# MLA attention scores: causal mask added by one float32r product over a reordered score row, with the mask constants relocated

A Trainium2 kernel in raw Bass, reviewed for correctness before it was run.

## The reference

~~~python
import jax, jax.numpy as jnp
from jax import lax
import numpy as np
import math
D_MODEL = 1024
BATCH = 1
SEQ = 256
DEPTH = 2
PLE_DIM = 256
N_MIXERS = 2
D_FF = 2816
FFN_HALF = 0.5
MLA_HEADS = 16
MLA_Q_RANK = 512
MLA_KV_RANK = 256
MLA_NOPE = 64
MLA_ROPE = 32
MLA_V = 64
ROPE_THETA = 10000.0
FOX_HEADS = 16
FOX_HEAD_DIM = 64
Q_BLOCK = 128
EPS = 1e-6
N_MLA_LAYERS = (DEPTH + N_MIXERS - 1) // N_MIXERS
N_FOX_LAYERS = DEPTH // N_MIXERS
def rms_norm(x, g):
    xf = x.astype(jnp.float32)
    y = xf * lax.rsqrt(jnp.mean(xf * xf, axis=-1, keepdims=True) + EPS)
    return (y * g.astype(jnp.float32)).astype(x.dtype)
def swiglu(x, w_in, w_out):
    gate, up = jnp.split(x @ w_in, 2, axis=-1)
    return (jax.nn.silu(gate) * up) @ w_out
def rope(x, pos):
    r = x.shape[-1]
    inv_freq = ROPE_THETA ** (-jnp.arange(0, r, 2, dtype=jnp.float32) / r)
    ang = pos.astype(jnp.float32)[:, :, None, None] * inv_freq
    cos = jnp.cos(ang).astype(x.dtype)
    sin = jnp.sin(ang).astype(x.dtype)
    x1, x2 = jnp.split(x, 2, axis=-1)
    return jnp.concatenate([x1 * cos - x2 * sin, x1 * sin + x2 * cos], axis=-1)
def block_causal_attention(q, k, v, decay=None):
    b, s, h, dk = q.shape
    dv = v.shape[-1]
    nb = s // Q_BLOCK
    scale = dk ** -0.5
    qb = q.reshape(b, nb, Q_BLOCK, h, dk).transpose(1, 0, 2, 3, 4)
    blk = jnp.arange(nb)
    k_pos = jnp.arange(s)
    c_k = None if decay is None else decay.transpose(0, 2, 1)
    def attend(qi, i, c_qi):
        logits = jnp.einsum('bqhd,bkhd->bhqk', qi, k).astype(jnp.float32) * scale
        if c_qi is not None:
            logits = logits + c_qi[:, :, :, None] - c_k[:, :, None, :]
        q_pos = i * Q_BLOCK + jnp.arange(Q_BLOCK)
        mask = k_pos[None, :] <= q_pos[:, None]
        logits = jnp.where(mask[None, None], logits, -jnp.inf)
        probs = jax.nn.softmax(logits, axis=-1)
        return jnp.einsum('bhqk,bkhd->bqhd', probs.astype(v.dtype), v)
    if decay is None:
        out = lax.map(lambda a: attend(a[0], a[1], None), (qb, blk))
    else:
        c_qb = decay.reshape(b, nb, Q_BLOCK, h).transpose(1, 0, 3, 2)
        out = lax.map(lambda a: attend(a[0], a[1], a[2]), (qb, blk, c_qb))
    return out.transpose(1, 0, 2, 3, 4).reshape(b, s, h, dv)
def mla_mixer(hn, pos, w_in, g_q_lat, w_uq, g_kv_lat, w_ukv, g_qn, g_kn, w_o):
    b, s, _ = hn.shape
    z = hn @ w_in
    c_q = z[..., :MLA_Q_RANK]
    c_kv = z[..., MLA_Q_RANK:MLA_Q_RANK + MLA_KV_RANK]
    k_pe = z[..., MLA_Q_RANK + MLA_KV_RANK:]
    q = (rms_norm(c_q, g_q_lat) @ w_uq).reshape(b, s, MLA_HEADS, MLA_NOPE + MLA_ROPE)
    kv = (rms_norm(c_kv, g_kv_lat) @ w_ukv).reshape(b, s, MLA_HEADS, MLA_NOPE + MLA_V)
    k_nope, v = kv[..., :MLA_NOPE], kv[..., MLA_NOPE:]
    k_pe_h = jnp.broadcast_to(k_pe[:, :, None, :], (b, s, MLA_HEADS, MLA_ROPE))
    k = jnp.concatenate([k_nope, k_pe_h], axis=-1)
    q = rms_norm(q, g_qn)
    k = rms_norm(k, g_kn)
    q = jnp.concatenate([q[..., :MLA_NOPE], rope(q[..., MLA_NOPE:], pos)], axis=-1)
    k = jnp.concatenate([k[..., :MLA_NOPE], rope(k[..., MLA_NOPE:], pos)], axis=-1)
    o = block_causal_attention(q, k, v)
    return o.reshape(b, s, MLA_HEADS * MLA_V) @ w_o
def fox_mixer(hn, w_in, b_f, g_qn, g_kn, w_o):
    b, s, _ = hn.shape
    hd = FOX_HEADS * FOX_HEAD_DIM
    z = hn @ w_in
    q = z[..., :hd].reshape(b, s, FOX_HEADS, FOX_HEAD_DIM)
    k = z[..., hd:2 * hd].reshape(b, s, FOX_HEADS, FOX_HEAD_DIM)
    v = z[..., 2 * hd:3 * hd].reshape(b, s, FOX_HEADS, FOX_HEAD_DIM)
    f_logit = z[..., 3 * hd:].astype(jnp.float32) + b_f.astype(jnp.float32)
    log_f = jax.nn.log_sigmoid(f_logit)
    decay = jnp.cumsum(log_f, axis=1)
    q = rms_norm(q, g_qn)
    k = rms_norm(k, g_kn)
    o = block_causal_attention(q, k, v, decay)
    return o.reshape(b, s, hd) @ w_o
def first_inputs(seed: int = 0) -> dict:
    key = jax.random.key(seed)
    ks = iter(jax.random.split(key, 40))
    def dense(shape, fan_in):
        return jax.random.normal(next(ks), shape, jnp.float32) * (fan_in ** -0.5)
    def gain(shape):
        return 1.0 + 0.1 * jax.random.normal(next(ks), shape, jnp.float32)
    x = jax.random.normal(next(ks), (BATCH, SEQ, D_MODEL), jnp.float32)
    p = jax.random.normal(next(ks), (DEPTH, BATCH, SEQ, PLE_DIM), jnp.float32)
    positions = jnp.broadcast_to(jnp.arange(SEQ, dtype=jnp.int32), (BATCH, SEQ))
    na, nf = N_MLA_LAYERS, N_FOX_LAYERS
    fox_in = 3 * FOX_HEADS * FOX_HEAD_DIM + FOX_HEADS
    return {
        "x": x,
        "p": p,
        "positions": positions,
        "g_ffn1": gain((DEPTH, D_MODEL)),
        "g_mix": gain((DEPTH, D_MODEL)),
        "g_ffn2": gain((DEPTH, D_MODEL)),
        "g_ple": gain((DEPTH, D_MODEL)),
        "ffn1_w_in": dense((DEPTH, D_MODEL, 2 * D_FF), D_MODEL),
        "ffn1_w_out": dense((DEPTH, D_FF, D_MODEL), D_FF),
        "ffn2_w_in": dense((DEPTH, D_MODEL, 2 * D_FF), D_MODEL),
        "ffn2_w_out": dense((DEPTH, D_FF, D_MODEL), D_FF),
        "ple_w_proj": dense((DEPTH, PLE_DIM, D_MODEL), PLE_DIM),
        "ple_w_gate": dense((DEPTH, D_MODEL, D_MODEL), D_MODEL),
        "mla_w_in": dense((na, D_MODEL, MLA_Q_RANK + MLA_KV_RANK + MLA_ROPE), D_MODEL),
        "mla_g_q_lat": gain((na, MLA_Q_RANK)),
        "mla_w_uq": dense((na, MLA_Q_RANK, MLA_HEADS * (MLA_NOPE + MLA_ROPE)), MLA_Q_RANK),
        "mla_g_kv_lat": gain((na, MLA_KV_RANK)),
        "mla_w_ukv": dense((na, MLA_KV_RANK, MLA_HEADS * (MLA_NOPE + MLA_V)), MLA_KV_RANK),
        "mla_g_qn": gain((na, MLA_NOPE + MLA_ROPE)),
        "mla_g_kn": gain((na, MLA_NOPE + MLA_ROPE)),
        "mla_w_o": dense((na, MLA_HEADS * MLA_V, D_MODEL), MLA_HEADS * MLA_V),
        "fox_w_in": dense((nf, D_MODEL, fox_in), D_MODEL),
        "fox_b_f": jax.random.uniform(next(ks), (nf, FOX_HEADS), jnp.float32, 1.0, 4.0),
        "fox_g_qn": gain((nf, FOX_HEAD_DIM)),
        "fox_g_kn": gain((nf, FOX_HEAD_DIM)),
        "fox_w_o": dense((nf, FOX_HEADS * FOX_HEAD_DIM, D_MODEL), FOX_HEADS * FOX_HEAD_DIM),
    }
def first_block(x, p, positions, g_ffn1, g_mix, g_ffn2, g_ple,
              ffn1_w_in, ffn1_w_out, ffn2_w_in, ffn2_w_out, ple_w_proj, ple_w_gate,
              mla_w_in, mla_g_q_lat, mla_w_uq, mla_g_kv_lat, mla_w_ukv,
              mla_g_qn, mla_g_kn, mla_w_o,
              fox_w_in, fox_b_f, fox_g_qn, fox_g_kn, fox_w_o):
    h = x
    for i in range(DEPTH):
        h = h + FFN_HALF * swiglu(rms_norm(h, g_ffn1[i]), ffn1_w_in[i], ffn1_w_out[i])
        hn = rms_norm(h, g_mix[i])
        j = i // N_MIXERS
        if i % N_MIXERS == 0:
            h = h + mla_mixer(hn, positions, mla_w_in[j], mla_g_q_lat[j], mla_w_uq[j],
                              mla_g_kv_lat[j], mla_w_ukv[j], mla_g_qn[j], mla_g_kn[j],
                              mla_w_o[j])
        else:
            h = h + fox_mixer(hn, fox_w_in[j], fox_b_f[j], fox_g_qn[j], fox_g_kn[j],
                              fox_w_o[j])
        h = h + FFN_HALF * swiglu(rms_norm(h, g_ffn2[i]), ffn2_w_in[i], ffn2_w_out[i])
        gate = jax.nn.sigmoid(rms_norm(h, g_ple[i]) @ ple_w_gate[i])
        h = h + gate * (p[i] @ ple_w_proj[i])
    return h
DEPTH_2 = 1
BRANCH_W = D_MODEL // 2
POOL_WINDOWS = (2, 4, 8, 16)
N_POOL_GROUPS = len(POOL_WINDOWS)
POOL_GROUP_W = BRANCH_W // N_POOL_GROUPS
DILATED_GROUPS = ((128, 1), (512, 4), (2048, 16))
N_ATT_GROUPS = len(DILATED_GROUPS)
HEAD_DIM = 64
HEADS_PER_GROUP = BRANCH_W // HEAD_DIM
N_ATT_HEADS = N_ATT_GROUPS * HEADS_PER_GROUP
QKV_W = N_ATT_HEADS * HEAD_DIM
NUM_BUCKETS = 32
MAX_DISTANCE = 1024
IN_W = 2 * BRANCH_W + 3 * QKV_W + BRANCH_W + 2 * D_MODEL
RMS_EPS = 1e-6
NEG_INF = -1e30
def _rmsnorm(x, g):
    xf = x.astype(jnp.float32)
    r = lax.rsqrt(jnp.mean(xf * xf, axis=-1, keepdims=True) + RMS_EPS)
    return (xf * r).astype(x.dtype) * g
def _t5_bucket(rel):
    nb = NUM_BUCKETS // 2
    ret = (rel > 0).astype(jnp.int32) * nb
    n = jnp.abs(rel)
    max_exact = nb // 2
    nf = jnp.maximum(n, 1).astype(jnp.float32)
    large = max_exact + (jnp.log(nf / max_exact) / math.log(MAX_DISTANCE / max_exact)
                         * (nb - max_exact)).astype(jnp.int32)
    large = jnp.minimum(large, nb - 1)
    return ret + jnp.where(n < max_exact, n, large)
def _multiscale_pool(u, w_pool, pool_scale):
    B, S, _ = u.shape
    ug = u.reshape(B, S, N_POOL_GROUPS, POOL_GROUP_W)
    cs = jnp.cumsum(ug.astype(jnp.float32), axis=1)
    cs = jnp.concatenate([jnp.zeros_like(cs[:, :1]), cs], axis=1)
    pos = jnp.arange(S, dtype=jnp.int32)[:, None]
    half = jnp.array([w // 2 for w in POOL_WINDOWS], dtype=jnp.int32)[None, :]
    lo = jnp.maximum(pos - half, 0)
    hi = jnp.minimum(pos + half - 1, S - 1)
    gidx = jnp.arange(N_POOL_GROUPS, dtype=jnp.int32)[None, :]
    win_sum = cs[:, hi + 1, gidx] - cs[:, lo, gidx]
    count = (hi - lo + 1).astype(jnp.float32)[None, :, :, None]
    pooled = (win_sum / count).astype(u.dtype) - ug
    mixed = jnp.einsum('bsgc,gcd->bsgd', pooled, w_pool)
    return mixed.reshape(B, S, BRANCH_W) * pool_scale
def _dilated_attention(q, k, v, rel_bias):
    B, S = q.shape[0], q.shape[1]
    n_blocks = S // Q_BLOCK
    scale = 1.0 / math.sqrt(HEAD_DIM)
    cfg = []
    for g, (window, dil) in enumerate(DILATED_GROUPS):
        n_side = window // (2 * dil)
        offs = jnp.arange(-n_side, n_side + 1, dtype=jnp.int32) * dil
        bias = rel_bias[_t5_bucket(offs)][:, g * HEADS_PER_GROUP:(g + 1) * HEADS_PER_GROUP]
        cfg.append((offs, bias.T.astype(jnp.float32), k[:, :, g], v[:, :, g]))
    def block(i):
        s0 = i * Q_BLOCK
        qpos = s0 + jnp.arange(Q_BLOCK, dtype=jnp.int32)
        qb = lax.dynamic_slice_in_dim(q, s0, Q_BLOCK, axis=1).astype(jnp.float32) * scale
        lses, outs = [], []
        for g, (offs, bias, kg_all, vg_all) in enumerate(cfg):
            nk = offs.shape[0]
            kpos = qpos[:, None] + offs[None, :]
            valid = (kpos >= 0) & (kpos < S)
            kidx = jnp.clip(kpos, 0, S - 1).reshape(-1)
            kg = jnp.take(kg_all, kidx, axis=1).reshape(B, Q_BLOCK, nk, HEADS_PER_GROUP, HEAD_DIM)
            vg = jnp.take(vg_all, kidx, axis=1).reshape(B, Q_BLOCK, nk, HEADS_PER_GROUP, HEAD_DIM)
            s = jnp.einsum('bqhd,bqkhd->bhqk', qb[:, :, g], kg.astype(jnp.float32))
            s = s + bias[None, :, None, :]
            s = jnp.where(valid[None, None], s, NEG_INF)
            lse = jax.nn.logsumexp(s, axis=-1)
            p = jnp.exp(s - lse[..., None])
            outs.append(jnp.einsum('bhqk,bqkhd->bqhd', p, vg.astype(jnp.float32)))
            lses.append(lse)
        wts = jax.nn.softmax(jnp.stack(lses, axis=0), axis=0)
        wts = jnp.transpose(wts, (0, 1, 3, 2))[..., None]
        out = jnp.sum(wts * jnp.stack(outs, axis=0), axis=0)
        return out.astype(q.dtype)
    o = lax.map(block, jnp.arange(n_blocks, dtype=jnp.int32))
    o = jnp.transpose(o, (1, 0, 2, 3, 4))
    return o.reshape(B, S, HEADS_PER_GROUP * HEAD_DIM)
def second_inputs(seed: int = 0) -> dict:
    key = jax.random.key(seed)
    ks = jax.random.split(key, 12)
    f32 = jnp.float32
    x = jax.random.normal(ks[0], (BATCH, SEQ, D_MODEL), f32)
    norm_gain = 1.0 + 0.05 * jax.random.normal(ks[1], (DEPTH_2, D_MODEL), f32)
    w_in = jax.random.normal(ks[2], (DEPTH_2, D_MODEL, IN_W), f32) * D_MODEL ** -0.5
    b_gate = 0.01 * jax.random.normal(ks[3], (DEPTH_2, 2, D_MODEL), f32)
    rel_bias = 0.5 * jax.random.normal(ks[4], (NUM_BUCKETS, N_ATT_HEADS), f32)
    w_pool = jax.random.normal(ks[5], (DEPTH_2, N_POOL_GROUPS, POOL_GROUP_W, POOL_GROUP_W), f32) * POOL_GROUP_W ** -0.5
    pool_scale = 1.0 + 0.1 * jax.random.normal(ks[6], (DEPTH_2, BRANCH_W), f32)
    w_proj_a = jax.random.normal(ks[7], (DEPTH_2, BRANCH_W, D_MODEL), f32) * BRANCH_W ** -0.5
    w_proj_b = jax.random.normal(ks[8], (DEPTH_2, BRANCH_W, D_MODEL), f32) * BRANCH_W ** -0.5
    w_out = jax.random.normal(ks[9], (DEPTH_2, D_MODEL, D_MODEL), f32) * D_MODEL ** -0.5
    final_gain = 1.0 + 0.05 * jax.random.normal(ks[10], (D_MODEL,), f32)
    return {"x": x, "norm_gain": norm_gain, "w_in": w_in, "b_gate": b_gate,
            "rel_bias": rel_bias, "w_pool": w_pool, "pool_scale": pool_scale,
            "w_proj_a": w_proj_a, "w_proj_b": w_proj_b, "w_out": w_out,
            "final_gain": final_gain}
def second_block(x, norm_gain, w_in, b_gate, rel_bias, w_pool, pool_scale,
              w_proj_a, w_proj_b, w_out, final_gain):
    B, S, D = x.shape
    splits = np.cumsum([BRANCH_W, BRANCH_W, QKV_W, QKV_W, QKV_W, BRANCH_W]).tolist()
    for l in range(DEPTH_2):
        h = _rmsnorm(x, norm_gain[l])
        z = h @ w_in[l]
        a_in, a_gate, q, k, v, b_gp, g_logits = jnp.split(z, splits, axis=-1)
        y_a = (_multiscale_pool(a_in, w_pool[l], pool_scale[l]) * jax.nn.silu(a_gate)) @ w_proj_a[l]
        shp = (B, S, N_ATT_GROUPS, HEADS_PER_GROUP, HEAD_DIM)
        att = _dilated_attention(q.reshape(shp), k.reshape(shp), v.reshape(shp), rel_bias)
        y_b = (att * jax.nn.silu(b_gp)) @ w_proj_b[l]
        gates = jax.nn.sigmoid(g_logits.reshape(B, S, 2, D) + b_gate[l])
        merged = gates[:, :, 0] * y_a + gates[:, :, 1] * y_b
        x = x + merged @ w_out[l]
    return _rmsnorm(x, final_gain)
def setup_inputs(seed=0):
    out = dict(first_inputs(seed))
    for name, value in second_inputs(seed + 1).items():
        if name != "x":
            out[name + "_2"] = value
    return out
def reference(
    x, p, positions, g_ffn1, g_mix, g_ffn2, g_ple, ffn1_w_in, ffn1_w_out, ffn2_w_in, ffn2_w_out,
    ple_w_proj, ple_w_gate, mla_w_in, mla_g_q_lat, mla_w_uq, mla_g_kv_lat, mla_w_ukv, mla_g_qn,
    mla_g_kn, mla_w_o, fox_w_in, fox_b_f, fox_g_qn, fox_g_kn, fox_w_o, norm_gain_2, w_in_2,
    b_gate_2, rel_bias_2, w_pool_2, pool_scale_2, w_proj_a_2, w_proj_b_2, w_out_2, final_gain_2,
):
    x = first_block(
        x, p, positions, g_ffn1, g_mix, g_ffn2, g_ple, ffn1_w_in, ffn1_w_out, ffn2_w_in,
        ffn2_w_out, ple_w_proj, ple_w_gate, mla_w_in, mla_g_q_lat, mla_w_uq, mla_g_kv_lat,
        mla_w_ukv, mla_g_qn, mla_g_kn, mla_w_o, fox_w_in, fox_b_f, fox_g_qn, fox_g_kn, fox_w_o,
    )
    return second_block(
        x, norm_gain_2, w_in_2, b_gate_2, rel_bias_2, w_pool_2, pool_scale_2, w_proj_a_2,
        w_proj_b_2, w_out_2, final_gain_2,
    )
_drawn_inputs = setup_inputs
def setup_inputs(seed=0):
    import zlib
    import numpy as np
    out = dict(_drawn_inputs(seed))
    spreads = {}
    factors = {'mla_g_q_lat': 3.292,
     'mla_g_qn': 3.404,
     'mla_g_kn': 3.43,
     'fox_g_qn': 3.068,
     'fox_g_kn': 2.706,
     'norm_gain_2': 3.971,
     'b_gate_2': 28.701,
     'rel_bias_2': 4.641,
     'pool_scale_2': 3.137}
    for name, (base, spread) in spreads.items():
        noise = np.random.default_rng([zlib.crc32(name.encode()), seed]).standard_normal(out[name].shape)
        drawn = base * np.exp(spread * noise) if base else spread * noise
        out[name] = __import__('jax').numpy.asarray(drawn.astype(out[name].dtype))
    for name, factor in factors.items():
        out[name] = (out[name] * factor).astype(out[name].dtype)
    return out
~~~

## The kernel before

This version passed the check below.

Parts that the change does not touch are left out, as marked.

~~~python
from contextlib import ExitStack
import numpy as np
import concourse.bass as bass
from concourse import mybir
F32 = mybir.dt.float32
F32R = mybir.dt.float32r
BF16 = mybir.dt.bfloat16
I32 = mybir.dt.int32
ALU = mybir.AluOpType
ACT = mybir.ActivationFunctionType
AX = mybir.AxisListType.X
P = 128
S = 256
NT = S // P
D = 1024
DK = D // P
FF = 2816
FCH = FF // 256
PLE = 256
H = 16
QR, KVR, ROPE, NOPE = 512, 256, 32, 64
DQ = NOPE + ROPE
LAT = QR + KVR + ROPE
HD = 64
G3, H8 = 3, 8
NH2 = G3 * H8
EPS = 1e-6
RING = 4
GC = 2048
NEG = -1.0e30
DILATED = ((128, 1), (512, 4), (2048, 16))
POOL_WINDOWS = (2, 4, 8, 16)
G_LAYER, G_QLAT, G_KVLAT, G_NORM2, G_POOL = 32, 64, 68, 70, 78
NORM_GAIN = [0, 8, 16, 24, 32, 40, 48, 56, G_NORM2]
# ... lines 35 to 40 left out
RES, RUN = 4, 64
UNITS = [(0, n) for n in range(4)] + [(1, n) for n in range(2)] + [(2, n) for n in range(2)]
NU = len(UNITS)
U_FILLS = (2 * NU, 2 * NU, 2 * NU, NU)
U_FIRST = 6
WIN_IN = [16 * sum(8 if UNITS[j][0] == 0 else 4 for j in range(i % 2, i + 1, 2)) for i in range(NU)]
B2_COMBINE = U_FIRST + 2 * NU + 2
NRUN = 7 + 2
TAB = NRUN * 128
def plan():
    sizes = {
# ... lines 52 to 57 left out
        "ple": (5, 4, (0, 0, 0, 0), (0, 0, 0, 0)),
        "b2": (40, 26, tuple([n + 2 * (b == 3) for b, n in enumerate(U_FILLS)]),
               tuple([n + 2 * (b == 3) for b, n in enumerate(U_FILLS)])),
    }
    order = [("n0", "norm"), ("f0", "ffn_t"), ("n1", "norm"), ("mla", "mla"), ("n2", "norm"),
# ... lines 63 to 75 left out
PLAN, NGROUPS = plan()
QUAD = 32
BATCHES = ((0, 3), (3, 6), (6, 9), (9, 11))
BATCH_PART = {3: (0, 0, 5), 4: (0, 5, 10), 5: (0, 10, 16), 6: (1, 0, 5), 7: (1, 5, 10), 8: (1, 10, 16),
              9: (2, 0, 5), 10: (2, 5, 10), 11: (2, 10, 16), 12: (3, 0, 4), 13: (3, 4, 8), 14: (3, 8, 12), 15: (3, 12, 16)}
EARLY_A = 2
# ... lines 82 to 84 left out
HEADS = heads_at()
TABLE_AT = (2, 4, 6)
S_FILL = 10
OT_READS = tuple(HEADS["mla"][1][b] + H for b in range(4))
OT_FILLS = tuple(HEADS["mla"][0][b] + (H // 2, H // 2, H, H)[b] for b in range(4))
SHARE_FILLS = (2, 2, 1, 1)
B2_END = tuple(HEADS["b2"][1][b] + U_FILLS[b] + SHARE_FILLS[b] for b in range(4))
PAIRS = H // 2
MLA_KV, MLA_Q = (4, 7), (5, 6, 8, 9)
MLA_KV_FILL, MLA_Q_FILL = (2, 6), (4, 5, 8, 9)
FOX_CHUNKS = [0, 2, 4, 1, 3, 5]
FOX_AT = {(7, 0): 0, (8, 0): 1, (8, 1): 2, (10, 0): 3, (10, 1): 4, (12, 0): 5, (12, 1): 6}
FOX_REST = 7
FOX_BLOCKS = ((0, 0), (1, 1), (1, 0))
FOX_SPLITS = (8, 10, 12, 16)
# ... lines 100 to 103 left out
def build(nc, I, out):
    with ExitStack() as ctx:
        def sem(name):
            return ctx.enter_context(nc.semaphore(name))
        top = [0]
        def sb(name, shape, dt=F32):
            n = int(np.prod(shape[1:])) * (2 if dt == BF16 else 4)
            t = nc.alloc_sbuf_tensor_at(name, list(shape), dt, offset=BASE + top[0])
            top[0] += (n + 31) // 32 * 32
            return t
        BASE = (nc.sbuf_base + 63) // 64 * 64
        raw = sb("raw", [P, RING, GC])
        wh = sb("wh", [P, RING, GC], F32R)
        wl = sb("wl", [P, RING, GC], F32R)
        h = sb("h", [P, NT, D])
        hn = sb("hn", [P, NT, D])
        x_at = top[0]
        xh = sb("xh", [P, DK, S], F32R)
        xl = sb("xl", [P, DK, S], F32R)
        ident = sb("ident", [P, P])
        tri = sb("tri", [P, P])
        ones = sb("ones", [P, P])
        identb = sb("identb", [P, P], BF16)
        nidentb = sb("nidentb", [P, P], BF16)
        causal = sb("causal", [P, 2 * P], BF16)
        gains = sb("gains", [P, 82])
        headg = sb("headg", [P, 4])
        tab = sb("tab", [P, 2, NT, 4, 16])
        ssq = sb("ssq", [P, NT])
        ssqh = sb("ssqh", [P, 2])
        rstd = sb("rstd", [P, NT])
        rstdp = sb("rstdp", [P, NT])
        mhalf = sb("mhalf", [P, 32])
        lss = sb("lss", [P, 2, NT])
        lrs = sb("lrs", [P, 2, NT])
        kss = sb("kss", [P, NT])
        hss = sb("hss", [P, 4, H])
        hrs = sb("hrs", [P, 4, H])
        nmx = sb("nmx", [P, NT, NH2])
        rs = sb("rs", [P, NT, NH2])
        rin = sb("rin", [P, NT, NH2])
        bf = sb("bf", [P, H])
        mxp = sb("mxp", [P, 2, NT])
        fl = sb("fl", [P, 3, NT, H])
        XB = (BASE + top[0] + 127) // 128 * 128
        def region():
            at = [0]
            def x(name, shape, dt=F32, offset=None):
                n = int(np.prod(shape[1:])) * (2 if dt == BF16 else 4)
                o = at[0] if offset is None else offset
                at[0] = max(at[0], o + (n + 31) // 32 * 32)
                return nc.alloc_sbuf_tensor_at(name, list(shape), dt, offset=XB + o)
            return x
# ... lines 157 to 167 left out
        x = region()
        qn = x("qn", [P, NT, H * DQ])
        kn = x("kn", [P, NT, H * DQ])
        vn = x("vn", [P, NT, H * HD])
        lat = x("lat", [P, NT, QR + KVR])
        o_l = NT * (H * DQ * 2 + H * HD + QR + KVR) * 4
        lh = x("lh", [P, 6, S], F32R)
        ll = x("ll", [P, 6, S], F32R)
        qkT = x("qkT", [P, 2, 2 * S], offset=o_l)
        probs = x("probs", [P, 2, 3 * P], offset=o_l + 4 * 1024)
        pT = x("pT", [P, 2, 3 * P], offset=o_l + 7 * 1024)
        sqb = x("sqb", [P, 2, H * DQ], offset=o_l + 12 * 1024)
        rt = x("rt", [P, 4, H, 16])
        kpe = x("kpe", [P, NT, ROPE])
        kpr = x("kpr", [P, NT, ROPE])
        x = region()
        x("below", [P, 1], offset=2 * (2 * FCH * S * 4) + 2 * NT * 256 * 4 + 2 * NT * 768 * 4 - 32)
        causal_f = x("causal_f", [P, P])
        onehot = x("onehot", [33, TAB])
        rb = x("rb", [33, NH2])
        tsb = x("tsb", [H8, TAB], offset=2 * (2 * FCH * S * 4) + 2 * NT * 256 * 4)
        hraw = x("hraw", [P, 4])
        rgain = x("rgain", [P, 2, ROPE])
        freq = x("freq", [P, 16])
        posi = x("posi", [P, NT], I32)
        posf = x("posf", [P, NT])
        ang = x("ang", [P, NT, 16])
        turns = x("turns", [P, NT, 16])
        rc = x("rc", [P, 2, NT, 16])
        wrap = x("wrap", [P, NT, 16])
        cs = x("cs", [P, 2, NT, 16])
        x = region()
        qf = x("qf", [P, NT, D])
        kf = x("kf", [P, NT, D])
        vf = x("vf", [P, NT, D])
        decay = x("decay", [P, NT, H, P])
        oh = x("oh", [P, DK, S], F32R)
# ... lines 205 to 249 left out
        acc_t = ctx.enter_context(nc.psum_tensor("acc", [P, NT, 2, 512], F32))
        M = ctx.enter_context(nc.psum_tensor("misc", [P, 4, 512], F32))
        scratch = nc.dram_tensor("bias_by_offset", (H8, NRUN, RUN, 128), F32, kind="Internal")
        compact = nc.dram_tensor("bias_table", (H8, TAB), F32, kind="Internal")
        decay_d = nc.dram_tensor("decay_rows", (NT, H, P), F32, kind="Internal")
        h_d = nc.dram_tensor("h_by_token", (S, D), F32, kind="Internal")
# ... lines 256 to 473 left out
        BY_FEATURES = [(t, k) for k in range(DK) for t in range(NT)]
        SMALL = 10
        TURN_AT = {"n1": 4}
        FIRST_SILU = {"f0": 0, "f1": 1, "f2": 2, "f3": 3}
        OH = {"mla": 0, "fox": 2, "b2": 2 + PAIRS}
        @block.tensor
        def _(pe):
# ... lines 481 to 534 left out
            def wide_first(g, q, ah_, al_):
# ... lines 536 to 544 left out
                mm.then_inc(w_used, 1)
            def wide_stage(g0, q, ah_, al_, kts, k_first=0, x_wait=None, between=None, tiled=False,
                           by_half=None):
                if not tiled:
# ... lines 549 to 551 left out
                for t in range(NT):
# ... lines 553 to 555 left out
                    for j in range(last + 1):
                        if t == 0 and j != by_half:
                            wait_group(g0 + j)
                        wide_tile(g0 + j, q, t, ah_, al_, k_first + 2 * j, j == 0, j == last,
                                  between if t and j == last else None, x_wait)
            def turn(b, cols, src, rows=P, m=ident):
                return pe.transpose(M[0:rows, b, cols], src, m[:, :])
            def turn_rows(name, t, rows=h, opened=None):
# ... lines 564 to 613 left out
            def ffn(name, nname, r, after, r_after, with_p=None):
# ... lines 615 to 629 left out
                for c in range(FCH):
# ... lines 631 to 634 left out
                    else:
                        for t in range(NT):
                            wide_tile(g + c, q, t, ah, al, 2 * c, False, c == FCH - 1,
                                      turn_h(after, r_after) if t and c == FCH - 1 else None)
                    if c == 0:
# ... lines 640 to 647 left out
                    if g0 == 0 and c in TABLE_AT:
# ... lines 649 to 651 left out
                        for n in range(2 if j == 2 else 1):
                            h0, c0, w = ((0, 0, 448), (0, 448, 448), (H8 * (1 + n), 896 + 128 * n, 128))[j]
                            mm = pe.matmul(M[0:H8, 3, 128 * n:128 * n + w], rb[:, h0:h0 + H8], onehot[:, c0:c0 + w],
                                           start=True, stop=True)
                        mm.then_inc(m_ready[3], 1)
            def heads(ready):
                base = HEADS["mla"][1]
                sq = PLAN["mla"][1] + S_FILL
                def turned(i):
                    ready(i)
                    tb, tn = i % 2, i // 2
                    open_m(tb, base[tb] + 2 * tn)
                    for t in range(NT):
                        turn(tb, slice(t * P, (t + 1) * P), qn[:, t, i * DQ:(i + 1) * DQ], DQ)
                    for t in range(NT):
                        mm = turn(tb, slice(S + t * P, S + (t + 1) * P), kn[:, t, i * DQ:(i + 1) * DQ], DQ)
                    mm.then_inc(m_ready[tb], 1)
                def scores(j, turn_first=None):
                    tb, tn = j % 2, j // 2
                    pe.wait_ge(m_read[tb], base[tb] + 2 * tn + 2)
                    s = j % 2
                    qT, kT = qkT[0:DQ, s, 0:S], qkT[0:DQ, s, S:2 * S]
                    open_acc(sq + j)
                    if j >= 5 and j % 2:
                        turn_first((j - 5) // 2)
                    sc = acc(sq + j, 1)
                    pe.matmul(sc[:, 0:P], qT[:, 0:P], kT[:, 0:P], start=True, stop=False)
                    pe.matmul(sc[:, 0:P], identb[:, :], causal[:, P:2 * P], start=False, stop=True)
                    pe.matmul(sc[:, P:3 * P], qT[:, P:S], kT, start=True, stop=False)
                    pe.matmul(sc[:, 2 * P:3 * P], identb[:, :], causal[:, P:2 * P],
                              start=False, stop=True).then_inc(acc_ready, 1)
                def probabilities(j):
                    pe.wait_ge(acc_read[(sq + j) % 2], acc_reads(sq + j))
                    open_m(2, base[2] + j)
                    for n in range(3):
                        mm = turn(2, slice(n * P, (n + 1) * P), probs[:, j % 2, n * P:(n + 1) * P])
                    mm.then_inc(m_ready[2], 1)
                def values(j):
                    pe.wait_ge(m_read[2], base[2] + j + 1)
                    open_m(3, base[3] + j)
                    blocks = [[(0, 0)], [(1, 0), (2, 1)]]
                    for t in range(NT):
                        for n, (col, kt) in enumerate(blocks[t]):
                            mm = pe.matmul(M[:, 3, t * HD:(t + 1) * HD], pT[:, j % 2, col * P:(col + 1) * P],
                                           vn[:, kt, j * HD:(j + 1) * HD],
                                           start=n == 0, stop=n == len(blocks[t]) - 1)
                    mm.then_inc(m_ready[3], 1)
                def step(i, turn_first, first_products):
                    if i < H:
                        turned(i)
                    if 0 <= i - 1 < H:
                        scores(i - 1, turn_first)
                    if 7 <= i <= H + 1:
                        first_products((i - 7) // 2, (i - 7) % 2)
                    if 0 <= i - 2 < H:
                        probabilities(i - 2)
                    if 0 <= i - 3 < H:
                        values(i - 3)
                def begin():
# ... lines 711 to 738 left out
            def turn_first(k):
# ... lines 740 to 742 left out
                pe.transpose(acc(PLAN["mla"][1] + S_FILL + 2 * k + 5, 1)[:, 3 * P:4 * P], hn[:, 0, k * P:(k + 1) * P],
                             ident[:, :])
            def first_products(k, part):
                q = PLAN["mla"][1]
# ... lines 747 to 749 left out
                for n in range(2):
                    s, w = o_slot(k, n)
                    dst = acc(q + 10 + H + n, 0)
                    if part == 0:
                        o_weights(k, n)
                        if k == 0:
                            pe.wait_ge(acc_read[(q + 8 + n) % 2], acc_reads(q + 8 + n))
                        pe.matmul(dst, hi, wh[:, s, w], start=k == 0, stop=False)
                    if part == n:
                        pe.matmul(dst, hi, wl[:, s, w], start=False, stop=False)
                if part == 0:
                    return
# ... lines 762 to 765 left out
                for n in range(2):
                    s, w = o_slot(k, n)
                    mm = pe.matmul(acc(q + 10 + H + n, 0), lo, wh[:, s, w], start=False, stop=k == DK - 1)
                    if k == DK - 1:
                        mm.then_inc(acc_ready, 1)
            def turn_behind(b, blocks):
                k = blocks[-1][1]
                pe.wait_ge(m_read[3], HEADS["mla"][1][3] + 2 * k + 2)
                open_m(b, OT_READS[b])
                for n, (t, k) in enumerate(blocks):
                    mm = turn(b, slice(n * P, n * P + P), hn[:, t, k * P:(k + 1) * P])
                mm.then_inc(m_ready[b], 1)
            def second_high(k):
# ... lines 779 to 785 left out
                for n in range(2):
                    o_weights(k, n)
                    s, w = o_slot(k, n)
                    if k == 0:
                        open_acc(fill + n)
                    pe.matmul(acc(fill + n, 1), xh[:, k, P:S], wh[:, s, w], start=k == 0, stop=False)
                    pe.matmul(acc(fill + n, 1), xh[:, k, P:S], wl[:, s, w], start=False, stop=False)
            def second_low(k):
                if k == 6:
# ... lines 795 to 847 left out
            for c in range(2):
                keys_values(c)
                for n in (2 * c, 2 * c + 1):
                    open_acc(q + MLA_Q_FILL[n])
                    wait_group(g + MLA_Q[n])
                    tall_group(g + MLA_Q[n], q + MLA_Q_FILL[n], lh, ll, 0, 4, 4 * DQ, True, True,
                               None if n else lambda t, k: pe.wait_ge(m_read[k // 2], r[k // 2] + 1))
            def mla_ready(i):
# ... lines 856 to 886 left out
            def ple(name, nname, r, after, r_after):
# ... lines 888 to 890 left out
                def gate_wait(t, k):
# ... lines 892 to 898 left out
                    ready(t, k)
                wide_stage(g, q, xh, xl, DK, 0, gate_wait, None, True, 2)
                wait_group(g + 4)
                pe.wait_ge(m_read[2], fr + 1)
# ... lines 903 to 920 left out
            def even(i):
                if i < PAIRS:
                    fill = q + fox_fill(1 if i < PAIRS // 2 else 4)
                    if i % (PAIRS // 2) == 0:
                        pe.wait_ge(acc_read[fill % 2], acc_reads(fill))
                    for b, src in enumerate((qf, kf)):
                        open_m(b, hr[b] + 2 * i)
                        for t in range(NT):
# ... lines 929 to 931 left out
                if 0 <= j < PAIRS:
# ... lines 933 to 935 left out
                    pe.wait_ge(m_read[2], hr[2] + 2 * j + 1)
                    pe.wait_ge(m_read[3], hr[3] + j + 1)
                    for lane in range(2):
                        rows, d = slice(lane * HD, (lane + 1) * HD), (2 * j + lane) * HD
                        pe.matmul(M[rows, 2, 0:S], vf[:, 0, d:d + HD],
                                  pTf[:, lane, :].rearrange("p (n q) -> p n q", n=3)[:, 0:3:2, :],
                                  start=True, stop=False)
                    for lane in range(2):
                        rows, d = slice(lane * HD, (lane + 1) * HD), (2 * j + lane) * HD
                        mm = pe.matmul(M[rows, 2, P:S], vf[:, 1, d:d + HD], pTf[:, lane, P:2 * P],
                                       start=False, stop=True)
                    mm.then_inc(m_ready[2], 1)
            def odd(i, between=None):
                if i < PAIRS:
                    for b in range(2):
                        pe.wait_ge(m_read[b], hr[b] + 2 * i + 1)
                    for lane in range(2):
                        pe.matmul(M[:, lane, 0:S], nidentb[:, :],
                                  causal[:, P:2 * P].unsqueeze(1).to_broadcast([P, NT, P]), start=True, stop=False)
                    for n, (t, kt) in enumerate(FOX_BLOCKS):
                        for lane in range(2):
                            rows = slice(lane * HD, (lane + 1) * HD)
                            mm = pe.matmul(M[:, lane, n * P:(n + 1) * P], qTf[rows, t * P:(t + 1) * P],
                                           kTf[rows, kt * P:(kt + 1) * P], start=t != kt, stop=n > 0)
                            if n == 2:
                                mm.then_inc(m_ready[lane], 1)
                if between:
                    between()
                j = i - 1
                if 0 <= j < PAIRS:
                    for lane in (1, 0):
                        pe.wait_ge(lane_ready[lane], j + 1)
                        open_m(2 + lane, hr[2 + lane] + (2 - lane) * j)
                        for n in range(3):
                            mm = turn(2 + lane, slice(n * P, (n + 1) * P), prf[:, j % 2, lane, n * P:(n + 1) * P])
                        mm.then_inc(m_ready[2 + lane], 1)
            def attend(at):
# ... lines 973 to 979 left out
            for k in range(DK):
                w = slice(k * H, (k + 1) * H)
                mm = pe.matmul(acc(q + 1, 0)[0:H, 0:S], wh[:, s, w], xh[:, k, :], start=k == 0, stop=False)
                if k == DK - 1:
                    mm.then_inc(acc_ready, 1)
                pe.matmul(acc(q + 1, 0)[0:H, 0:S], wh[:, s, w], xl[:, k, :], start=False, stop=False)
                mm = pe.matmul(acc(q + 1, 0)[0:H, 0:S], wl[:, s, w], xh[:, k, :], start=False, stop=k == DK - 1)
            mm.then_inc(w_used, 1)
            for n in range(1, 6):
                fill = q + fox_fill(n)
                open_acc(fill)
                for k in range(2):
                    w = fox_group(n) + k
                    wait_group(g + w)
                    for half in range(2):
# ... lines 995 to 1005 left out
                        if (w, half) == (3, 0):
                            pe.wait_ge(acc_read[(q + 1) % 2], acc_reads(q + 1))
                            open_m(3, r[3])
                            for t in range(NT):
                                mm = pe.transpose(M[:, 3, t * H:(t + 1) * H], flT[:, t * P:(t + 1) * P],
                                                  ident[0:H, 0:H])
                            mm.then_inc(m_ready[3], 1)
                        if (w, half) == (4, 1):
                            pe.wait_ge(forget_in, 2)
                            open_m(3, r[3] + 1)
                            pe.matmul(M[:, 3, 0:H], tri[:, :], fl[:, 2, 0, :], start=True, stop=True)
                            pe.matmul(M[:, 3, H:2 * H], ones[:, :], fl[:, 2, 0, :], start=True, stop=False)
                            pe.matmul(M[:, 3, H:2 * H], tri[:, :], fl[:, 2, 1, :], start=False,
                                      stop=True).then_inc(m_ready[3], 1)
                        if (w, half) == (5, 0):
                            open_m(3, r[3] + 2)
# ... lines 1022 to 1215 left out
            wide_stage(g + 34, q + B2_PB, ybh, ybl, 4, 0,
                       lambda t, k: pe.wait_ge(yb_done, 2) if t + k == 0 else None, lambda: turn_merged(0), True)
            def merged_wait(t, k):
                if t == 0 and k == 4:
# ... lines 1220 to 1232 left out
        def _(act):
            act.dma_start(ident[:, :], I["c_mats"][0]).then_inc(ident_in, 16)
            act.dma_start(gains[:, :], I["gains"]).then_inc(gains_in, 16)
            done = [2]
# ... lines 1237 to 1274 left out
            def round_x(name, r, t, k):
# ... lines 1276 to 1282 left out
                act.activation(x_cols(xh, r, k, t), turned(r, k, t), ACT.Copy,
                               scale=gains[:, c:c + 1]).then_inc(xh_done, 1)
            def norm(name, r, before=None, gate=False):
                for t in range(NT):
                    for k in range(DK):
# ... lines 1288 to 1409 left out
            queries(2)
            square_keys(1)
            act.activation(rs[:, 0, 0:1], gains[:, 0:1], ACT.Exp)
            queries(3)
            def heads():
                f, _ = HEADS["mla"]
                sq = PLAN["mla"][1] + S_FILL
                def copy_queries(i):
                    tb, tn = i % 2, i // 2
                    act.wait_ge(m_ready[tb], f[tb] + tn + 1)
                    if i >= 2:
                        act.wait_ge(acc_ready, sq + i - 1)
                    act.activation(qkT[0:DQ, i % 2, 0:S], M[0:DQ, tb, 0:S], ACT.Copy,
                                   scale=headg[0:DQ, 0:1]).then_inc(m_read[tb], 1)
                def exponentials(j):
                    act.wait_ge(max_done, j + 1)
                    if j >= 2:
                        act.wait_ge(m_ready[2], f[2] + j - 1)
                    for t, (a, b) in enumerate(((0, P), (P, 3 * P))):
                        act.activation(probs[:, j % 2, a:b], acc(sq + j, 1)[:, a:b], ACT.Exp,
                                       bias=nmx[:, t, j:j + 1], scale=hrs[:, t, j:j + 1],
                                       accum_out=rs[:, t, j:j + 1]).then_inc(acc_read[(sq + j) % 2], 1)
                def step(i, round_first):
                    if i < H:
                        copy_queries(i)
                    if 0 <= i - 1 < H:
                        exponentials(i - 1)
                    if i % 2 == 0:
                        round_first(i // 2 - 3)
                def begin():
                    for i in range(3):
                        copy_queries(i)
                    exponentials(0)
                    copy_queries(3)
                    exponentials(1)
                    copy_queries(4)
                    exponentials(2)
# ... lines 1447 to 1476 left out
            def ple(name, nname, r, after, r_after):
                g, q, _, _ = PLAN[name]
                def sigmoids(t):
                    for n in range(2):
                        tile_ready(act, q + n, t, g + 3)
                        act.activation(gate[:, t, 512 * n:512 * n + 512], acc(q + n, t), ACT.Sigmoid,
                                       scale=scaled(r, t)).then_inc(acc_read[(q + n) % 2], 1)
                norm(nname, r, lambda t: split_to(g + 4), True)
                for t in range(NT):
                    squares(r, t)
# ... lines 1487 to 1489 left out
                if after != "n8":
                    norm(after, r_after)
                    return
                for n, (t, k) in enumerate(BY_FEATURES):
                    round_x(after, r_after, t, k)
                    if n in (8, 9):
# ... lines 1496 to 1502 left out
            def even(i):
# ... lines 1504 to 1506 left out
                if 0 <= i - 1 < PAIRS:
                    j = i - 1
                    act.wait_ge(rin_done, H + j + 1)
                    for t, (a, b) in enumerate(((0, P), (P, 3 * P))):
                        part = prf[:, j % 2, 1, a:b]
                        e = act.activation(part, part, ACT.Copy, scale=rin[:, t, 2 * j + 1:2 * j + 2])
# ... lines 1513 to 1517 left out
            def odd(i):
# ... lines 1519 to 1522 left out
                if i < PAIRS:
                    for lane in range(2):
                        act.wait_ge(m_read[lane], hr[lane] + 2 * i + 2)
                        for t, (a, b) in enumerate(((0, P), (P, 3 * P))):
                            part = prf[:, i % 2, lane, a:b]
                            e = act.activation(part, part, ACT.Exp, scale=-1.0, bias=nmx[:, t, 2 * i + lane:2 * i + lane + 1],
# ... lines 1529 to 1675 left out
        def _(dve):
# ... lines 1677 to 1710 left out
            def split_to(n):
                for g in range(done[0], min(n, NGROUPS)):
                    split(g)
                done[0] = max(done[0], min(n, NGROUPS))
            def split_halves():
                g = done[0]
# ... lines 1717 to 1730 left out
            def rest(name, r, t):
                for k in range(DK):
                    if r + t == 0 and k != 1:
                        piece(max(k - 1, 0))
                    rest_x(name, r, t, k, DK * t + k)
            def scaled(r, t):
# ... lines 1737 to 1740 left out
            def angles_reduced():
# ... lines 1742 to 1754 left out
                for part in (c1, c2, c3):
                    link(dve.scalar_tensor_tensor(ang[:, :, :], turns[:, :, :], -part, ang[:, :, :],
                                                  ALU.mult, ALU.add))
                link(dve.tensor_scalar(rc[:, 0, :, :], ang[:, :, :], float(np.pi / 2), None, ALU.add))
                link(dve.tensor_scalar(wrap[:, :, :], rc[:, 0, :, :], float(np.pi), -2.0 * float(np.pi),
                                       ALU.is_gt, ALU.mult))
                link(dve.tensor_tensor(rc[:, 0, :, :], rc[:, 0, :, :], wrap[:, :, :], ALU.add))
                lim = float(np.nextafter(np.float32(np.pi), np.float32(0)))
                link(dve.tensor_scalar(rc[:, 0, :, :], rc[:, 0, :, :], lim, -lim, ALU.min, ALU.max))
                dve.tensor_scalar(rc[:, 1, :, :], ang[:, :, :], lim, -lim, ALU.min, ALU.max).then_inc(angles, 1)
            def head_constants():
                dve.memset(headg[:, 1:4], 1.0).then_inc(v_step, 1)
                link(dve.memset(headg[:, 0:1], DQ ** -0.5))
                steps[0] += 1
                dve.wait_ge(v_step, steps[0])
                for n, scale in enumerate((DQ ** -0.5, 1.0, -HD ** -0.5, 1.0)):
                    rows = HD if n < 2 else P
                    link(dve.tensor_scalar(headg[0:rows, n:n + 1], hraw[0:rows, n:n + 1], scale, None, ALU.mult))
                link(dve.tensor_copy(identb[:, :], ident[:, :]))
                link(dve.tensor_scalar(nidentb[:, :], ident[:, :], -1.0, None, ALU.mult))
                dve.memset(causal[:, 0:P], 0.0)
                link(dve.tensor_copy(causal[:, P:2 * P], causal_f[:, :]))
                link(dve.memset(rb[32:33, :], NEG))
            def rope_tables():
                dve.wait_ge(sines, 1)
                for n in range(2):
                    for t in range(NT):
                        for c, (half, fn) in enumerate(((0, 0), (1, 1), (0, 1), (1, 0))):
                            link(dve.tensor_tensor(tab[:, n, t, c, :], rgain[:, n, 16 * half:16 * half + 16],
                                                   cs[:, fn, t, :], ALU.mult))
                dve.tensor_copy(mxp[:, 0, :], posf[:, :]).then_inc(const_ready, 1)
            def residual(q, g, scale, t):
                for n in range(2):
                    tile_ready(dve, q + n, t, g)
                    part = h[:, t, 512 * n:512 * n + 512]
                    dve.scalar_tensor_tensor(part, acc(q + n, t), scale, part, ALU.mult, ALU.add)\
                       .then_inc(acc_read[(q + n) % 2], 1)
            def next_norm(name, r, q, g, scale, more=1):
                if name == "n1":
                    at = TURN_AT[name]
# ... lines 1795 to 1890 left out
            def rotate(eng, x1, x2, table, tmp, ln):
                for n, (x, c) in enumerate(((x1, 0), (x2, 1), (x1, 2), (x2, 3))):
                    ln(eng.tensor_tensor(tmp[n], x, table[c], ALU.mult))
                ln(eng.tensor_tensor(x1, tmp[0], tmp[1], ALU.subtract))
# ... lines 1895 to 1905 left out
            def sum_keys(c, t):
                dve.wait_ge(heads_sq, 2 * NT * c + t + 1)
                o = hss[:, 2 + t, 8 * c:8 * c + 8]
                link(dve.tensor_reduce(o, heads3(sqb[:, t, 1024 * c:1024 * c + 512], NOPE), AX, ALU.add))
                dve.tensor_scalar(o, o, kss[:, t:t + 1], None, ALU.add).then_inc(heads_ss, 1)
            def sum_queries(c, t):
                dve.wait_ge(heads_sq, 2 * NT * c + NT + t + 1)
                dve.tensor_reduce(hss[:, t, 8 * c:8 * c + 8], heads3(sqb[:, t, 768 * c:768 * c + 768], DQ),
                                  AX, ALU.add).then_inc(heads_ss, 1)
            def scale_keys(c, t):
                dve.wait_ge(heads_rstd, 2 * NT * c + t + 1)
                kv = heads3(kn[:, t, :], DQ)[:, 8 * c:8 * c + 8]
                by = hrs[:, 2 + t, 8 * c:8 * c + 8].unsqueeze(2)
                dve.tensor_tensor(kv[:, :, 0:NOPE], kv[:, :, 0:NOPE], by.to_broadcast([P, 8, NOPE]), ALU.mult)
                dve.tensor_tensor(kv[:, :, NOPE:DQ], kpe[:, t, :].unsqueeze(1).to_broadcast([P, 8, ROPE]),
                                  by.to_broadcast([P, 8, ROPE]), ALU.mult).then_inc(heads_ready, 1)
            def keys_values(c, n):
                fill = q + MLA_KV_FILL[c] + n
# ... lines 1924 to 1955 left out
            queries(2)
            split_to(g + 11)
            queries(3)
            def heads():
                f, r = HEADS["mla"]
                sq = PLAN["mla"][1] + S_FILL
                def copy_keys(i):
                    tb, tn = i % 2, i // 2
                    dve.wait_ge(m_ready[tb], f[tb] + tn + 1)
                    if i >= 2:
                        dve.wait_ge(acc_ready, sq + i - 1)
                    dve.wait_ge(m_read[tb], r[tb] + 2 * tn + 1)
                    dve.tensor_scalar(qkT[0:DQ, i % 2, S:2 * S], M[0:DQ, tb, S:2 * S],
                                      headg[0:DQ, 1:2], None, ALU.mult).then_inc(m_read[tb], 1)
                def maxima(j):
                    dve.wait_ge(acc_ready, sq + j + 1)
                    sc = acc(sq + j, 1)
                    mx = mxp[:, j % 2, :]
                    dve.tensor_reduce(mx[:, 0:1], sc[:, 0:P], AX, ALU.max, negate=True)
                    link(dve.tensor_reduce(mx[:, 1:2], sc[:, P:3 * P], AX, ALU.max, negate=True))
                    if j % 8 == 0:
                        dve.wait_ge(heads_rstd, 2 * NT * (j // 8) + 2 * NT)
                    dve.tensor_tensor(nmx[:, :, j], mx, hrs[:, 0:NT, j], ALU.mult).then_inc(max_done, 1)
                def copy_turned(j):
                    dve.wait_ge(m_ready[2], f[2] + j + 1)
                    if j >= 2:
                        dve.wait_ge(m_ready[3], f[3] + j - 1)
                    dve.tensor_copy(pT[:, j % 2, :], M[:, 2, 0:3 * P]).then_inc(m_read[2], 1)
                    dve.wait_ge(acc_read[(sq + j) % 2], acc_reads(sq + j))
                    dve.reciprocal(rin[:, :, j:j + 1], rs[:, :, j:j + 1]).then_inc(rin_done, 1)
                def outputs(j):
                    dve.wait_ge(m_ready[3], f[3] + j + 1)
                    dve.wait_ge(rin_done, j + 1)
                    dve.tensor_tensor(hn[:, :, j * HD:(j + 1) * HD],
                                      M[:, 3, 0:2 * HD].rearrange("p (t d) -> p t d", t=NT),
                                      rin[:, :, j:j + 1].to_broadcast([P, NT, HD]), ALU.mult)\
                       .then_inc(m_read[3], 1)
                def step(i):
# ... lines 1994 to 2113 left out
            def sum_heads(m):
                for t in range(NT):
                    dve.wait_ge(heads_sq, 8 + 2 * m + t + 1)
                    dve.tensor_reduce(hss[:, t, 8 * (m % 2):8 * (m % 2) + 8], heads3(sqf[:, m % 2, t, :], HD),
                                      AX, ALU.add).then_inc(heads_ss, 1)
            def scale_heads(m):
                n = m + m // 2
# ... lines 2121 to 2231 left out
            def odd(i):
                if i < NU:
                    grp, n = UNITS[i]
                    for lane in range(2):
# ... lines 2236 to 2253 left out
                        dve.wait_ge(m_read[lane], hr[lane] + 2 * i + 2)
                        dve.tensor_reduce(nv, pv, AX, ALU.max, negate=True).then_inc(max_done, 1)
                if i:
                    grp, n = UNITS[i - 1]
# ... lines 2258 to 2411 left out
        def _(pool):
# ... lines 2413 to 2426 left out
            pool.dma_start(tri[:, :], I["c_mats"][1]).then_inc(small_in, 16)
            pool.dma_start(causal_f[:, :], I["c_mats"][2]).then_inc(small_in, 16)
            pool.dma_start(onehot[:, :], I["c_onehot"]).then_inc(small_in, 16)
            pool.dma_start(rb[0:32, :], I["rel_bias_2"]).then_inc(small_in, 16)
# ... lines 2431 to 2574 left out
_AS_IS = ["x", "p", "ffn1_w_in", "ffn1_w_out", "ffn2_w_in", "ffn2_w_out", "ple_w_proj", "ple_w_gate", "mla_w_in",
          "mla_w_uq", "mla_w_ukv", "mla_w_o", "fox_w_in", "fox_b_f", "fox_w_o", "w_in_2", "b_gate_2",
          "rel_bias_2", "w_pool_2", "w_proj_a_2", "w_proj_b_2", "w_out_2", "final_gain_2"]
_OUTS = [((1, S, D), "float32")]
def kernel(**inputs):
# ... lines 2580 to 2595 left out
    for name, a in arrays.items():
        feed[f"in_{name}_dram"] = a
        I[name] = nc.dram_tensor(f"in_{name}_dram", a.shape, mybir.dt.from_np(a.dtype), kind="ExternalInput").ap()
    out = nc.dram_tensor("out_0_dram", _OUTS[0][0], F32, kind="ExternalOutput").ap()
# ... lines 2600 to 2603 left out
~~~

## The change

Each MLA head spent two bf16 mask matmuls, one per diagonal block of the scores. The score row is reordered to q1k0, q1k1, q0k0, so that the two diagonal blocks are adjacent and one matmul of an identity against a broadcast causal block masks both. The identity and mask become float32r copies `identr` and `causalr`, built once in `head_constants`. The bf16 identity and the unused zero half of `causal` are dropped, and the maxima, exponentials and value products follow the new block order.

~~~diff
--- before.py
+++ after.py
@@ -122,11 +122,10 @@
         xl = sb("xl", [P, DK, S], F32R)
         ident = sb("ident", [P, P])
         tri = sb("tri", [P, P])
         ones = sb("ones", [P, P])
-        identb = sb("identb", [P, P], BF16)
         nidentb = sb("nidentb", [P, P], BF16)
-        causal = sb("causal", [P, 2 * P], BF16)
+        causal = sb("causal", [P, P], BF16)
         gains = sb("gains", [P, 82])
         headg = sb("headg", [P, 4])
         tab = sb("tab", [P, 2, NT, 4, 16])
         ssq = sb("ssq", [P, NT])
@@ -182,8 +181,10 @@
         kpr = x("kpr", [P, NT, ROPE])
         x = region()
         x("below", [P, 1], offset=2 * (2 * FCH * S * 4) + 2 * NT * 256 * 4 + 2 * NT * 768 * 4 - 32)
         causal_f = x("causal_f", [P, P])
+        identr = x("identr", [P, P], F32R)
+        causalr = x("causalr", [P, P], F32R)
         onehot = x("onehot", [33, TAB])
         rb = x("rb", [33, NH2])
         tsb = x("tsb", [H8, TAB], offset=2 * (2 * FCH * S * 4) + 2 * NT * 256 * 4)
         hraw = x("hraw", [P, 4])
@@ -674,12 +675,12 @@
                     open_acc(sq + j)
                     if j >= 5 and j % 2:
                         turn_first((j - 5) // 2)
                     sc = acc(sq + j, 1)
-                    pe.matmul(sc[:, 0:P], qT[:, 0:P], kT[:, 0:P], start=True, stop=False)
-                    pe.matmul(sc[:, 0:P], identb[:, :], causal[:, P:2 * P], start=False, stop=True)
-                    pe.matmul(sc[:, P:3 * P], qT[:, P:S], kT, start=True, stop=False)
-                    pe.matmul(sc[:, 2 * P:3 * P], identb[:, :], causal[:, P:2 * P],
+                    pe.matmul(sc[:, 2 * P:3 * P], qT[:, 0:P], kT[:, 0:P], start=True, stop=False)
+                    pe.matmul(sc[:, 0:2 * P], qT[:, P:S], kT, start=False, stop=False)
+                    pe.matmul(sc[:, P:3 * P], identr[:, :],
+                              causalr[:, :].unsqueeze(1).to_broadcast([P, NT, P]),
                               start=False, stop=True).then_inc(acc_ready, 1)
                 def probabilities(j):
                     pe.wait_ge(acc_read[(sq + j) % 2], acc_reads(sq + j))
                     open_m(2, base[2] + j)
@@ -688,9 +689,9 @@
                     mm.then_inc(m_ready[2], 1)
                 def values(j):
                     pe.wait_ge(m_read[2], base[2] + j + 1)
                     open_m(3, base[3] + j)
-                    blocks = [[(0, 0)], [(1, 0), (2, 1)]]
+                    blocks = [[(2, 0)], [(0, 0), (1, 1)]]
                     for t in range(NT):
                         for n, (col, kt) in enumerate(blocks[t]):
                             mm = pe.matmul(M[:, 3, t * HD:(t + 1) * HD], pT[:, j % 2, col * P:(col + 1) * P],
                                            vn[:, kt, j * HD:(j + 1) * HD],
@@ -950,9 +951,9 @@
                     for b in range(2):
                         pe.wait_ge(m_read[b], hr[b] + 2 * i + 1)
                     for lane in range(2):
                         pe.matmul(M[:, lane, 0:S], nidentb[:, :],
-                                  causal[:, P:2 * P].unsqueeze(1).to_broadcast([P, NT, P]), start=True, stop=False)
+                                  causal[:, :].unsqueeze(1).to_broadcast([P, NT, P]), start=True, stop=False)
                     for n, (t, kt) in enumerate(FOX_BLOCKS):
                         for lane in range(2):
                             rows = slice(lane * HD, (lane + 1) * HD)
                             mm = pe.matmul(M[:, lane, n * P:(n + 1) * P], qTf[rows, t * P:(t + 1) * P],
@@ -1424,9 +1425,9 @@
                 def exponentials(j):
                     act.wait_ge(max_done, j + 1)
                     if j >= 2:
                         act.wait_ge(m_ready[2], f[2] + j - 1)
-                    for t, (a, b) in enumerate(((0, P), (P, 3 * P))):
+                    for t, (a, b) in enumerate(((2 * P, 3 * P), (0, 2 * P))):
                         act.activation(probs[:, j % 2, a:b], acc(sq + j, 1)[:, a:b], ACT.Exp,
                                        bias=nmx[:, t, j:j + 1], scale=hrs[:, t, j:j + 1],
                                        accum_out=rs[:, t, j:j + 1]).then_inc(acc_read[(sq + j) % 2], 1)
                 def step(i, round_first):
@@ -1769,12 +1770,12 @@
                 dve.wait_ge(v_step, steps[0])
                 for n, scale in enumerate((DQ ** -0.5, 1.0, -HD ** -0.5, 1.0)):
                     rows = HD if n < 2 else P
                     link(dve.tensor_scalar(headg[0:rows, n:n + 1], hraw[0:rows, n:n + 1], scale, None, ALU.mult))
-                link(dve.tensor_copy(identb[:, :], ident[:, :]))
+                link(dve.tensor_copy(identr[:, :], ident[:, :]))
+                link(dve.tensor_copy(causalr[:, :], causal_f[:, :]))
                 link(dve.tensor_scalar(nidentb[:, :], ident[:, :], -1.0, None, ALU.mult))
-                dve.memset(causal[:, 0:P], 0.0)
-                link(dve.tensor_copy(causal[:, P:2 * P], causal_f[:, :]))
+                link(dve.tensor_copy(causal[:, :], causal_f[:, :]))
                 link(dve.memset(rb[32:33, :], NEG))
             def rope_tables():
                 dve.wait_ge(sines, 1)
                 for n in range(2):
@@ -1970,10 +1971,10 @@
                 def maxima(j):
                     dve.wait_ge(acc_ready, sq + j + 1)
                     sc = acc(sq + j, 1)
                     mx = mxp[:, j % 2, :]
-                    dve.tensor_reduce(mx[:, 0:1], sc[:, 0:P], AX, ALU.max, negate=True)
-                    link(dve.tensor_reduce(mx[:, 1:2], sc[:, P:3 * P], AX, ALU.max, negate=True))
+                    dve.tensor_reduce(mx[:, 0:1], sc[:, 2 * P:3 * P], AX, ALU.max, negate=True)
+                    link(dve.tensor_reduce(mx[:, 1:2], sc[:, 0:2 * P], AX, ALU.max, negate=True))
                     if j % 8 == 0:
                         dve.wait_ge(heads_rstd, 2 * NT * (j // 8) + 2 * NT)
                     dve.tensor_tensor(nmx[:, :, j], mx, hrs[:, 0:NT, j], ALU.mult).then_inc(max_done, 1)
                 def copy_turned(j):
~~~

## The check

The check is the build for the chip, then a run in the instruction-level simulator with its race detector on. The run must end, and the outputs must be finite and agree with the reference within bounds. The ways it can end:

A. it passes
B. a data race: two accesses to the same memory (SBUF, PSUM or DRAM) that nothing orders, a PSUM bank conflict among them
C. a semaphore race: a wait that different increments can meet, or an increment or clear that is not ordered with a wait and can change what the wait sees
D. deadlock or hang: instructions wait on each other for ever, whether the build finds the cycle, the simulator stops, or the run times out
E. NaN or inf turns up in an output or on the way
F. wrong values: finite, but they differ from the reference by more than the check allows
G. a read of memory that was never written or still holds another tile's data, or an access out of bounds
H. the build refuses the kernel: no space, an operand or instruction that the hardware rules do not allow, or a check of the builder such as low-precision accumulation
I. the chip stops the program with an error

## The review, before the run

**Block order.** `sc[:, 2P:3P]` holds q0k0, and `sc[:, 0:2P]` holds q1 against both key blocks. The masked span `P:3P` is therefore q1k1 and q0k0, the two diagonal blocks. `maxima` and `exponentials` use `2P:3P` for t=0 and `0:2P` for t=1. `values` uses `[[(2, 0)], [(0, 0), (1, 1)]]`. All four agree. `probabilities` and `copy_turned` move all three blocks without regard to order.

**PSUM flags.** The first product has `start=True`, which clears the written-bits of the whole bank. The second, with `start=False`, overwrites columns 0:2P because their bits are clear. The third adds onto P:3P, already written. This is the single-`first_mm` idiom the Trainium skill's PSUM page allows. The `turn_first` transpose into `3P:4P` comes before the group, and clearing bits keeps its data. Safe.

**Semaphores.** There is still one `acc_ready` increment per head, two `acc_read` increments from the exponentials, and one `max_done`. No count changes. The added `link` calls keep their own step count.

**Fox mask.** `causal` shrinks to `[P, P]`, and both its writer and the fox reader now use `causal[:, :]`. It stays in the permanent area. Safe.

**Dtypes.** Both operands of the mask product are F32R and are produced by converting copies. Mixing this product with fp32 products in one group follows the earlier bf16 mixture. Nothing looks refused.

**Space.** The permanent area shrinks by 512 bytes and the constants region grows by 1024. From the visible sizes this seems to fit.

**Lifetime of `identr` and `causalr`.** This deserves the least trust. `identb` was allocated with `sb(...)` and was permanent. The new tensors come from `x(...)` in the constants region, and every `region()` starts again at `XB`.

- Constants region: `below` sits at 2·22528 + 4096 + 12288 − 32 and takes 32 bytes, so the next offset is 61440. `causal_f` is 61440–61952, `identr` 61952–62464, `causalr` 62464–62976.
- MLA region: `o_l` = 2·(3072 + 1024 + 768)·4 = 38912. `sqb` at `o_l + 12 * 1024` is 51200, with 12288 bytes, so it ends at 63488. Its t=1 half is 57344–63488.

Both new constants lie inside `sqb[:, 1, :]`, at elements 1152–1408.

`sum_keys(1, 1)` reads `sqb[:, t, 1024 * c:1024 * c + 512]`, elements 1024–1536 or bytes 61440–63488. `sum_queries(1, 1)` reads elements 768–1536, bytes 60416–63488. Those squares must have been written first. ScalarE runs `square_keys(1)` and `queries(3)` before `heads()`. The other constants here tolerate this: `causal_f` is consumed in `head_constants`, and `onehot` by the table products during the first FFN. `identr` and `causalr` are read by `scores(j)` for all 16 heads, after the squares of `square_keys(1)` have landed. No visible line rebuilds them.

`scores` waits on `m_read[tb]`, which `copy_queries` raises on ScalarE after the squares of `square_keys(1)` in program order. Squares to PE read is therefore ordered, assuming the elided `queries` body does the squaring on ScalarE. The old `head_constants` writes are long before. An elided later writer into this area during the heads could still race.

**Numerics.** The mask term becomes squaresᵀ·squares over 128 partitions, in place of 0 and a large negative number. Future keys are no longer excluded, and large positive column-dependent terms enter the logits of both diagonal blocks. The row maximum is taken from the same PSUM values, so the exponentials stay bounded and the sums positive. The result is finite and wrong in every MLA head, and it carries through the residual stream. The memory has been written, so no unwritten NaN is read.

Chances: A 3%, B 7%, C 1%, D 1%, E 2%, F 81%, G 2%, H 3%, I 0%.

Forecast: F

## The result

The version read memory that it had not written, or went out of bounds.

~~~text
RuntimeError: Attempt to read data for sbuf tensor identr_104 (id: 61) accessed memory that's potentially conflicting with
  - sqb_98 (line 154, 
~~~

## The repair

A later version passed the same check. Against the failing version:

~~~diff
--- before.py
+++ after.py
@@ -176,33 +176,33 @@
         probs = x("probs", [P, 2, 3 * P], offset=o_l + 4 * 1024)
         pT = x("pT", [P, 2, 3 * P], offset=o_l + 7 * 1024)
         sqb = x("sqb", [P, 2, H * DQ], offset=o_l + 12 * 1024)
         rt = x("rt", [P, 4, H, 16])
         kpe = x("kpe", [P, NT, ROPE])
         kpr = x("kpr", [P, NT, ROPE])
         x = region()
         x("below", [P, 1], offset=2 * (2 * FCH * S * 4) + 2 * NT * 256 * 4 + 2 * NT * 768 * 4 - 32)
         causal_f = x("causal_f", [P, P])
-        identr = x("identr", [P, P], F32R)
-        causalr = x("causalr", [P, P], F32R)
         onehot = x("onehot", [33, TAB])
         rb = x("rb", [33, NH2])
         tsb = x("tsb", [H8, TAB], offset=2 * (2 * FCH * S * 4) + 2 * NT * 256 * 4)
         hraw = x("hraw", [P, 4])
         rgain = x("rgain", [P, 2, ROPE])
         freq = x("freq", [P, 16])
         posi = x("posi", [P, NT], I32)
         posf = x("posf", [P, NT])
         ang = x("ang", [P, NT, 16])
         turns = x("turns", [P, NT, 16])
         rc = x("rc", [P, 2, NT, 16])
         wrap = x("wrap", [P, NT, 16])
         cs = x("cs", [P, 2, NT, 16])
+        identr = x("identr", [P, P], F32R, offset=68 * 1024)
+        causalr = x("causalr", [P, P], F32R, offset=68 * 1024 + 512)
         x = region()
         qf = x("qf", [P, NT, D])
         kf = x("kf", [P, NT, D])
         vf = x("vf", [P, NT, D])
         decay = x("decay", [P, NT, H, P])
         oh = x("oh", [P, DK, S], F32R)
         qTf = x("qTf", [P, S])
         kTf = x("kTf", [P, S])
         prf = x("prf", [P, 2, 2, 3 * P])
~~~

## Which parts matter

Each of these was run through the same check:

- only the part of the repair at lines 200 to 200 (from `x = region()`) of the failing version: passed the check

## Why

**The fault.** The failing version replaces a permanent constant with one from a reused region. `identb` was made by `sb(...)`, which moves `top` past each tensor, and no later `sb(...)` call takes its bytes. The replacements are `identr = x("identr", [P, P], F32R)` and `causalr = x("causalr", [P, P], F32R)`. Every `region()` counts again from the same `XB`, so tensors of different regions share bytes unless their offsets keep them apart.

**The addresses, from `XB`.**
- Constants: `below` ends at 61440, and `causal_f` takes 61440–61952. `identr` takes 61952–62464 and `causalr` 62464–62976.
- MLA: `o_l` is 38912, so `sqb` starts at 38912 + 12288 = 51200. It is 12288 bytes long and ends at 63488. Its t = 1 half starts at 57344.

Both constants therefore lie wholly inside `sqb[:, 1, :]`, at elements 1152–1408.

**The order of events.**
1. `head_constants` writes the two constants.
2. In the MLA phase the head squares are put into `sqb`. The writers' bodies are left out. `sum_keys` with c = 1, t = 1 reads elements 1024–1536, and `sum_queries` with c = 1, t = 1 reads 768–1536, so the constants' bytes must have been written by then.
3. ScalarE runs `square_keys(1)` and `queries(3)` ahead of the code of `heads()`. `scores` waits on `m_read[tb]`, which `copy_queries` and `copy_keys` raise.
4. The mask product in `scores` reads `identr[:, :]`. The bytes now belong to `sqb`, and the simulator refuses the read: "Attempt to read data for sbuf tensor identr_104 (id: 61) accessed memory that's potentially conflicting with", followed by `sqb_98`.

In code order the first reader shown is `scores(0)`. The refusal stops the run, so no output is compared.

**The repair.** The lines that cure it are the two new allocations at `offset=68 * 1024` and `offset=68 * 1024 + 512`. After `sqb`, `rt` ends at 67584, `kpe` at 67840 and `kpr` at 68096. The new constants occupy 69632–70656, above all of the MLA region. They are also above the rest of the constants region, which ends at 68992 in the failing version and 1024 bytes lower once the old lines are removed. The squares no longer land on the identity or the mask. This removes the overwrite itself and does not merely quiet the check.

The run of parts decides which lines count. The insertion before `x = region()` passed alone, with the old two declarations still in place. The later assignments rebind the names, and the old allocations are then unused space. Deleting the old lines only gives 1024 bytes back to the region.

The reordered score row, the shared accumulation group, the F32R mask product and the single-block `causal` are unchanged in the repair. They passed with it.

**Not settled.** The message is cut off, so it does not show which instruction read `identr`, nor which write of `sqb` was recorded. Which squares lay there at that moment depends on lines left out. Putting both constants back in the permanent area with `sb(...)` should also cure it if the space allows, at 1024 bytes: not run.

## On a chip

Yes, it would do harm: by the shared addresses and the order in the code, the mask product would multiply squares from `sqb` instead of the identity and the mask, so the diagonal score blocks would be wrongly masked and the MLA output wrong. This rests on the code alone; nothing shown ran on a chip.

## The review in hindsight

The review named the cause exactly: both constants inside `sqb[:, 1, :]` at elements 1152–1408, read by `scores` after the squares of `square_keys(1)` landed. It then chose F and gave G only 2%.

The step that went wrong is "The memory has been written, so no unwritten NaN is read", taken together with "The result is finite and wrong". It treated an unwritten read as the only way a read could fail, and assumed the run would go on to the comparison of outputs.

The case it had worked out was a read through one tensor's handle of bytes last written through another's: two separate `alloc_sbuf_tensor_at` allocations, `identr` and `sqb`, over the same addresses. That is a read of memory that still holds another tensor's data, and the simulator refuses it at the read itself, before any output exists to compare. Its ordering argument, that `scores` follows the squares, holds for those of `square_keys(1)`, which ScalarE runs before `heads()`. It should also have led to the conclusion that the stale read itself would be reported first.

## What to carry to other kernels

When a constant moves from a permanent allocation into a region whose bytes are reused, find its last reader and compare its byte range with every tensor whose writes are not ordered after that reader. Neighbours in the same region may be safe there only because they are used up early. In this simulator an ordinary matmul's read of an SBUF tensor whose bytes another tensor has since overwritten is stopped at the read, so such an overlap shows as a refused read before it can show as wrong output.
